# A change to a kernel

A Trainium2 kernel in Tile for eight cores. Each change is traced through the code before it is run; then its result is given, and at the end why.

## The inputs

From the reference program:

~~~python
D_MODEL = 1024
BATCH = 1
SEQ = 256
DEPTH = 2
HEAD_DIM = 64
NORM_EPS = 1e-6
A_HEADS = 8
A_WIDTH = A_HEADS * HEAD_DIM
A_PATTERNS = ((128, 1), (512, 4), (2048, 16))
A_ROT_DIMS = HEAD_DIM // 4
A_ROPE_THETA = 500000.0
B_Q_HEADS = 8
B_KV_HEADS = 2
B_Q_WIDTH = B_Q_HEADS * HEAD_DIM
B_KV_WIDTH = B_KV_HEADS * HEAD_DIM
B_ROPE_THETA = 10000.0
GRID_W = 64
Q_BLOCK = 128
IN_SPLITS = (A_WIDTH, A_WIDTH, A_WIDTH, B_Q_WIDTH, B_KV_WIDTH, B_KV_WIDTH, D_MODEL, D_MODEL)
IN_COLS = sum(IN_SPLITS)
IN_OFFSETS = tuple(int(v) for v in np.cumsum(IN_SPLITS)[:-1])
N_EXPERTS = 32
N_GROUPS = 4
EXPERTS_PER_GROUP = N_EXPERTS // N_GROUPS
TOP_K = 2
D_FF_EXPERT = D_MODEL // 2
MOE_BLOCK = 256
kernel_name = "hybrid_dilated_gqa_grouped_moe_block"
_drawn_inputs = setup_float32
def setup_float32(seed: int = 0) -> dict:
    key = jax.random.key(0)
    ks = jax.random.split(key, 18)
    def nrm(k, shape, scale):
        return jax.random.normal(k, shape, jnp.float32) * scale
    return {
        "x": nrm(ks[0], (BATCH, SEQ, D_MODEL), 1.0),
        "c": nrm(ks[1], (BATCH, D_MODEL), 1.0),
        "w_ada": nrm(ks[2], (DEPTH, D_MODEL, 6 * D_MODEL), 0.5 * D_MODEL ** -0.5),
        "b_ada": nrm(ks[3], (DEPTH, 6 * D_MODEL), 0.02),
        "g_mix": 1.0 + nrm(ks[4], (DEPTH, D_MODEL), 0.02),
        "w_in": nrm(ks[5], (DEPTH, D_MODEL, IN_COLS), D_MODEL ** -0.5),
        "qn_a": 1.0 + nrm(ks[6], (DEPTH, HEAD_DIM), 0.02),
        "kn_a": 1.0 + nrm(ks[7], (DEPTH, HEAD_DIM), 0.02),
        "qn_b": 1.0 + nrm(ks[8], (DEPTH, HEAD_DIM), 0.02),
        "kn_b": 1.0 + nrm(ks[9], (DEPTH, HEAD_DIM), 0.02),
        "w_pa": nrm(ks[10], (DEPTH, A_WIDTH, D_MODEL), A_WIDTH ** -0.5),
        "w_pb": nrm(ks[11], (DEPTH, B_Q_WIDTH, D_MODEL), B_Q_WIDTH ** -0.5),
        "w_out": nrm(ks[12], (DEPTH, D_MODEL, D_MODEL), D_MODEL ** -0.5),
        "g_ffn": 1.0 + nrm(ks[13], (DEPTH, D_MODEL), 0.02),
        "w_router": nrm(ks[14], (D_MODEL, N_EXPERTS), D_MODEL ** -0.5),
        "w_gate": nrm(ks[15], (DEPTH, N_EXPERTS, D_MODEL, D_FF_EXPERT), D_MODEL ** -0.5),
        "w_up": nrm(ks[16], (DEPTH, N_EXPERTS, D_MODEL, D_FF_EXPERT), D_MODEL ** -0.5),
        "w_down": nrm(ks[17], (DEPTH, N_EXPERTS, D_FF_EXPERT, D_MODEL), D_FF_EXPERT ** -0.5),
    }
def setup_float32(seed=0):
    import zlib
    import numpy as np
    out = dict(_drawn_inputs(seed))
    spreads = {}
    factors = {'g_mix': 5.549, 'qn_a': 8.0, 'kn_a': 5.848, 'qn_b': 8.0, 'kn_b': 5.854}
    for name, (base, spread) in spreads.items():
        noise = np.random.default_rng([zlib.crc32(name.encode()), seed]).standard_normal(out[name].shape)
        drawn = base * np.exp(spread * noise) if base else spread * noise
        out[name] = jnp.asarray(drawn.astype(out[name].dtype))
    for name, factor in factors.items():
        out[name] = (out[name] * factor).astype(out[name].dtype)
    return out
def setup_inputs():
    return {k: jnp.asarray(v).astype(jnp.bfloat16) for k, v in setup_float32(0).items()}
~~~

## The kernel

This version passes the check below. Parts that the changes do not touch are left out, as marked.

~~~python
import numpy as np
from concourse import mybir, bass
ACT = mybir.ActivationFunctionType
OP = mybir.AluOpType
AX = mybir.AxisListType
BF = mybir.dt.bfloat16
F32 = mybir.dt.float32
I32 = mybir.dt.int32
G = [list(range(8))]
ALL = ("core_a", "core_b", "hbm")
CAP = 64
LIM = 64
# ... lines 13 to 28 left out
def _consts():
    C = np.ones((128, 256), np.float32)
    S = np.zeros((128, 256), np.float32)
    RT = np.zeros((128, 128), np.float32)
    t = np.arange(256)
    def rot(base, half, theta, pos):
        fr = np.float32(theta) ** (-np.arange(half, dtype=np.float32) / np.float32(half))
        ang = pos.astype(np.float32)[:, None] * fr
        c, s = np.cos(ang), np.sin(ang)
        for i in range(half):
            a, b = base + i, base + half + i
            C[a], C[b] = c[:, i], c[:, i]
            S[a], S[b] = -s[:, i], s[:, i]
            RT[a, b] = RT[b, a] = 1.0
    rot(0, 8, 500000.0, t)
    rot(64, 16, 10000.0, t // 64)
    rot(96, 16, 10000.0, t % 64)
    BO = np.zeros((128, 128), np.float32)
# ... lines 47 to 53 stand in the diff
        mult += ((t[:, None] % d) == (t[None] % d)) & (np.abs(t[:, None] // d - t[None] // d) <= r)
    lm = np.where(mult > 0, np.log(np.maximum(mult, 1)), -1e30).astype(np.float32)
    import ml_dtypes
    b = ml_dtypes.bfloat16
    hi = lm.astype(b)
    lo = np.where(mult > 0, lm - hi.astype(np.float32), 0).astype(b)
    def tokmajor(m):
        return m.reshape(2, 128, 256).transpose(1, 0, 2).reshape(128, 512)
    U = np.triu(np.ones((128, 128)), 1).astype(b)
    iota = np.arange(1, CAP + 1, dtype=np.float32)
    iota = np.tile(np.where(iota <= LIM, iota, -1000.0), (128, 1)).astype(b)
    cb = np.concatenate([np.eye(128).astype(b), tokmajor(hi), tokmajor(lo), U, np.ones((128, 128)).astype(b), iota], 1)
    return cf, cb
def kernel(tc, ins, outs):
    nc = tc.nc
    V, A, T, P, SY = nc.vector, nc.scalar, nc.tensor, nc.gpsimd, nc.sync
    cf_np, cb_np = _consts()
    cf_d = nc.inline_tensor(cf_np, "cst_f")
    cb_d = nc.inline_tensor(cb_np, "cst_b")
    pid = SY.partition_id()
    pidv = V.partition_id()
    pida = A.partition_id()
    with (
        tc.sbuf_pool(name="cst", bufs=1) as cst,
        tc.sbuf_pool(name="wk", bufs=1) as wk,
        tc.sbuf_pool(name="wp", bufs=1) as wp,
        tc.sbuf_pool(name="ew", bufs=12) as ew,
        tc.psum_pool(name="ps", bufs=1) as psp,
# ... lines 82 to 98 stand in the diff
            hist = []
            def wload(out, in_):
                i = SY.dma_start(out=out, in_=in_)
                if len(hist) >= DEPTH:
                    tc.add_manual_dep(i.ins, hist[-DEPTH].ins.name, mybir.DependencyInfo(mybir.DependencyClass.Sync, mybir.DependencyReason.DATA), reason="throttle")
                hist.append(i)
                return i
            wada0 = ew.tile([128, 8, 2, 128], BF, name="wada0", tag="w")
            for j in (1, 0):
                wload(wada0[:, :, j, :], ins["w_ada"][0].rearrange("(p k) n -> p k n", k=8)[:, :, bass.ds(pid * 128 + j * 1024, 128)])
            cin = cst.tile([128, 8], BF, name="cin")
            A.dma_start(out=cin[:], in_=ins["c"][0].rearrange("(p k) -> p k", k=8))
            xin = cst.tile([128, 2, 128], BF, name="xin")
            A.dma_start(out=xin[:], in_=ins["x"][0].rearrange("(t p) d -> p t d", p=128))
            cb = cst.tile([128, cb_np.shape[1]], BF, name="cb")
            A.dma_start(out=cb[:, 0:128], in_=cb_d[:, 0:128])
            vin = cst.tile([20, 128], BF, name="vin")
            P.dma_start(out=vin[12:14, :], in_=ins["g_mix"][:, :])
            P.dma_start(out=vin[14:16, :], in_=ins["g_ffn"][:, :])
            P.dma_start(out=vin[16:18, 0:64], in_=ins["qn_a"][:, :])
            P.dma_start(out=vin[16:18, 64:128], in_=ins["qn_b"][:, :])
            P.dma_start(out=vin[18:20, 0:64], in_=ins["kn_a"][:, :])
            P.dma_start(out=vin[18:20, 64:128], in_=ins["kn_b"][:, :])
            SY.dma_start(out=vin[0:12, :], in_=ins["b_ada"][:, :].rearrange("l (j n) -> (l j) n", n=1024)[:, bass.ds(pid * 128, 128)])
            cf = cst.tile([128, cf_np.shape[1]], F32, name="cf")
            win = {}
            def load_win(l, part):
# ... lines 126 to 128 left out
                src = ins["w_in"][l].rearrange("(r p) n -> p r n", p=128)
# ... lines 130 to 141 left out
            wpp, wo = {}, {}
            def load_wp(l):
                w = wp.tile([128, 8, 128], BF, name="wpp", tag="wpp", bufs=2)
# ... lines 145 to 147 left out
                w2 = wp.tile([128, 8, 128], BF, name="wo", tag="wo", bufs=2)
# ... lines 149 to 151 left out
            def load_exp(l, e):
# ... lines 153 to 156 left out
                for tl, nm in ((g, "w_gate"), (u, "w_up"), (d, "w_down")):
                    src = ins[nm][l, e].rearrange("(r p) n -> p r n", p=128)
# ... lines 159 to 162 left out
            def load_ada(l):
                n = 2 if l == 0 else 3
                lo = 2048 if l == 0 else 0
# ... lines 166 to 188 left out
            identb = cb[:, 0:128]
            LMh = cb[:, 128:640].rearrange("p (t k) -> p t k", t=2)
            LMl = cb[:, 640:1152].rearrange("p (t k) -> p t k", t=2)
            Utri = cb[:, 1152:1280]
            onesb = cb[:, 1280:1408]
            Ct, St = cf[:, 0:256], cf[:, 256:512]
            RT, BO, identf = cf[:, 512:640], cf[:, 640:768], cf[:, 768:896]
            iotaS = cb[:, 1408:1408 + CAP]
            eps = cst.tile([128, 1], F32, name="eps")
            V.memset(eps[:], 1e-6)
            one = cst.tile([128, 1], F32, name="one")
# ... lines 200 to 207 left out
            vec = cst.tile([128, 20], F32, name="vec")
# ... lines 209 to 223 left out
            mod = {0: {}, 1: {}}
# ... lines 225 to 233 left out
            def ada_part(l, bank):
                if l == 0:
                    condr[0] = silu_c(cinr[:], 1, "r")
                nch = 4 if l == 0 else 6
                pp = ps(bank, [128, nch, 8, 2])
                for j in range(nch):
                    for s_ in range(8):
                        col = j * 1024 + s_ * 128
                        T.matmul(pp[:, j, s_, :], wadaB[l][col // 2048][:, col % 2048:col % 2048 + 128], condr[0][:, 0, :], start=True, stop=True)
                q = wk.tile([128, 8, nch], F32, name="adaq%d" % l)
                V.tensor_copy(q[:].rearrange("p s j -> p j s"), pp[:, :, :, 0])
                V.tensor_tensor(q[:].rearrange("p s j -> p j s"), q[:].rearrange("p s j -> p j s"), pp[:, :, :, 1], OP.add)
                rq = wk.tile([128, 8, nch], F32, name="adar%d" % l)
                collective(rq[:], q[:], "R p S f -> S p R f", "rearrange")
                m = cst.tile([128, nch], F32, name="mod%d" % l)
                V.tensor_reduce(m[:], rq[:].rearrange("p r j -> p j r"), AX.X, OP.add)
                o = 2 if l == 0 else 0
                V.tensor_tensor(m[:], m[:], vec[:, 6 * l + o:6 * l + 6], OP.add)
                for j in range(nch):
                    mod[l][o + j] = m[:, j:j + 1]
            gs = {}
            def mkgs(l, which):
                src = vec[:, (12 if which == 1 else 14) + l:(12 if which == 1 else 14) + l + 1]
                sc = mod[l][1 if which == 1 else 4]
                g_ = cst.tile([128, 1], F32, name="gs%d%d" % (l, which))
                V.scalar_tensor_tensor(g_[:], sc, 1.0, src, OP.add, OP.mult)
                gs[l, which] = g_[:]
            mkgs(0, 1)
            diag, wrs, shr, qcol = {}, {}, {}, {}
            wrf = cst.tile([128, 32], F32, name="wrf")
            V.tensor_copy(wrf[:], wrb[:])
            def prep(l):
                mkgs(l, 2)
                r = cst.tile([128, 160], F32, name="diag%d" % l)
                V.tensor_scalar(r[:, 0:128], identf, gs[l, 2], None, OP.mult)
                V.tensor_scalar(r[:, 128:160], wrf[:], gs[l, 2], None, OP.mult)
                diag[l] = r
                pr = ps(3, [128, 32])
                T.matmul(pr[:], mod[l][3].to_broadcast([128, 128]), wrf[:], start=True, stop=True)
                s = cst.tile([128, 32], F32, name="shr%d" % l)
                V.tensor_copy(s[:], pr[:])
                shr[l] = s
            def collective(dst, src, pat, kind="repeat"):
                with tc.collective(replica_groups=G, shared_outs=[dst], sems=1) as cc:
# ... lines 278 to 307 stand in the diff
                                T.matmul(pg[:, i, f * 64:(f + 1) * 64], wgt[:, r, f * 128:(f + 1) * 128], XT[:, r, e * 64:(e + 1) * 64], start=(r == 0), stop=(r == 7))
                    s_ = wk.tile([128, 256], F32, name="s_", tag="s_", bufs=2)
                    act(s_[:], pg[:, 0, :], ACT.Silu)
                    hd = wk.tile([128, 256], BF, name="hd", tag="hd", bufs=4)
                    V.tensor_tensor(hd[:], pg[:, 1, :], s_[:], OP.mult)
                    hid[e] = hd
# ... lines 314 to 328 stand in the diff
                                T.matmul(pY[64 * i:64 * i + 64, :], hid[e][:, f * 64:(f + 1) * 64], ewt[l, e][2][:, f, n * 512:(n + 1) * 512], start=(f == 0), stop=(f == 3))
# ... lines 330 to 336 stand in the diff
                            T.matmul(pc[:, h, :], Y[:, pr_, r * 128:(r + 1) * 128], PwT[:, pr_, :], start=(pr_ == 0), stop=(pr_ == 1))
                        g2 = sh2[:, r, 1:2]
                        if rnd:
                            V.scalar_tensor_tensor(p5[:, r, :], pc[:, h, :], g2, p5[:, r, :], OP.mult, OP.add)
                        elif h == 0:
                            V.tensor_scalar(p5[:, r, :], pc[:, h, :], g2, None, OP.mult)
# ... lines 343 to 357 stand in the diff
                V.tensor_tensor(p1[:, 513:514], mod[l][0], p1[:, 256:257], OP.subtract)
                V.tensor_copy(p1f[:, 257:259], pss[:])
# ... lines 360 to 378 stand in the diff
                    n = 0
                    for r in range(8):
                        for o in (0, 257):
# ... lines 382 to 416 stand in the diff
                    for r in range(8):
                        for o in (0, 257):
                            T.matmul(pvv[:, t, :], r1[:, r, o + t * 128:o + (t + 1) * 128], w[:, r, 256:384], start=(n == 0), stop=(n == 15))
                            n += 1
                psv = ps(7, [128, 1])
                n = 0
                for r in range(8):
# ... lines 424 to 440 stand in the diff
                    V.tensor_scalar(sg[:, i, :], sg[:, i, :], shg[:], -80.0, OP.add, OP.max)
# ... lines 442 to 599 stand in the diff
                    for e in range(4):
                        load_exp(1, e)
                r5 = wk.tile([128, 8, 256], BF, name="r5", tag="rA")
                if l == 0:
                    collective(r5[:], p5[:], "R p S f -> S p R f", "rearrange")
                    pz = ps(2, [128, 256])
                    for r in range(8):
                        T.matmul(pz[:], identb, r5[:, r, :], start=(r == 0), stop=(r == 7))
                    x3 = wk.tile([128, 256], F32, name="x", tag="x", bufs=2)
                    V.tensor_tensor(x3[:], pz[:], x[:], OP.add)
                    x = x3
                else:
                    pO = [ps(3 + t, [128, 128]) for t in range(2)]
                    for t in range(2):
                        T.matmul(pO[t][:], x[:, t * 128:(t + 1) * 128], identf, start=True, stop=False)
                    collective(r5[:], p5[:], "R p S f -> S p R f", "rearrange")
            p6 = wk.tile([128, 2, 128], BF, name="p6")
            for t in range(2):
# ... lines 618 to 624 stand in the diff
                (SY if t == 0 else A).dma_start(out=ov[:, t], in_=r6[:, :, t * 128:(t + 1) * 128])
        main(False)
        flag = cst.tile([128, 1], F32, name="flag")
        V.tensor_reduce(flag[:], cnt[:], AX.X, OP.max)
        flagi = cst.tile([128, 1], I32, name="flagi")
# ... lines 630 to 634 stand in the diff
~~~

## The check

Each version is built for the chip and then run in the instruction-level simulator with its race detector on. The run must end, and the outputs must be finite and agree with the reference within bounds. A version can fail by a data race, a semaphore race, a deadlock, NaN or inf, wrong values, a read of memory that it has not written, or a refusal by the build. The simulator fills memory that was never written with NaN and refuses most reads of bytes that still belong to an earlier tile. Tile gives a tile its slot at its first write; tiles of one tag take their slots in the order in which the code first writes them, while other ready work may be reordered; a deadlock over slots is found when the kernel is built. The race detector takes semaphore waits and drains, with what follows from them, as order. Queue order serves between TensorE's matmuls and transposes, except in the row-tile case below; on another engine it does not order a compute instruction's write after an earlier compute instruction's read, whatever the distance. It also counts as data races, when nothing orders them, two engines on one PSUM bank and 32-partition quadrant, reads included; two matmuls from different row tiles of one tiling mode into one bank and quadrant; and two Pool instructions in which different Q7 cores both read or both write the same 16 partitions, the cores being counted from each operand's start partition. A wait on an engine's compute instruction covers its earlier compute instructions. Most reads of SBUF or PSUM bytes last written under another tensor's name are refused, padding included.

## Change 1, to the kernel above

~~~diff
--- before.py
+++ after.py
@@ -47,7 +47,7 @@
     BO[:64, :64] = 1.0 / 64
     BO[64:, 64:] = 1.0 / 64
     ID = np.eye(128, dtype=np.float32)
-    cf = np.concatenate([C, S, RT, BO, ID], 1).astype(np.float32)
+    cf = np.concatenate([C, RT @ S, RT, BO, ID], 1).astype(np.float32)
     mult = np.zeros((256, 256), np.float32)
     for w, d in ((128, 1), (512, 4), (2048, 16)):
         r = w // (2 * d)
@@ -82,17 +82,20 @@
     ):
         def ps(i, shape, dt=F32):
             return psp.tile(shape, dt, name="b%d" % i, tag="b%d" % i)
-        seq = []
+        seq = {"t": None, "a": []}
+        def nodep(i, j, why):
+            tc.add_manual_dep(i.ins, j.ins.name, mybir.DependencyInfo(mybir.DependencyClass.NoSync, mybir.DependencyReason.DATA), reason=why)
         def act(*a, **k):
             i = A.activation(*a, **k)
-            return order(i)
-        def order(i):
-            if seq:
-                tc.add_manual_dep(i.ins, seq[-1].ins.name, mybir.DependencyInfo(mybir.DependencyClass.NoSync, mybir.DependencyReason.DATA), reason="table")
-            seq.append(i)
+            if seq["t"] is not None:
+                nodep(i, seq["t"], "table")
+            seq["a"].append(i)
             return i
         def table(name):
-            order(A.preload_act_table_set(name))
+            i = A.preload_act_table_set(name)
+            for j in seq["a"]:
+                nodep(i, j, "table")
+            seq["t"], seq["a"] = i, []
         table("natural_log_exp_and_others")
         cnt = cst.tile([128, 2], F32, name="cnt")
         def main(slow):
@@ -278,30 +281,27 @@
                     (recv,) = cc.sems
                     inc = cc.remote_dma_broadcast_einops(dst, src, remote_sem=recv, **{kind: pat})
                     cc.wait_inc(recv, inc, acquire=[dst])
-            def moe_pass(l, rnd, pm, rs2, wo4, r4, p5):
-                Pd = wk.tile([128, 2, 4, CAP], BF, name="Pd")
-                for t in range(2):
-                    for e in range(4):
-                        V.tensor_scalar(Pd[:, t, e, :], iotaS, pm[:, t, e:e + 1], rs2[:, t:t + 1], OP.is_equal, OP.mult)
+            def dispatch(pm, rs2, r4, t, pX):
+                Pd = wk.tile([128, 4, CAP], BF, name="Pd%d" % t)
+                for e in range(4):
+                    V.tensor_scalar(Pd[:, e, :], iotaS, pm[t][:, e:e + 1], rs2[t][:], OP.is_equal, OP.mult)
+                for r in range(8):
+                    T.matmul(pX[r // 2][:, r % 2, :], r4[t][:, r, 0:128], Pd[:].rearrange("p e s -> p (e s)"), start=(t == 0 and r % 2 == 0), stop=(t == 1), skip_group_check=True)
+            def moe_pass(l, rnd, pm, wo4, pX, p5):
                 XT = wk.tile([128, 8, 4 * CAP], BF, name="XT")
-                for q in range(4):
-                    pX = ps(2 + q, [128, 2, 256])
-                    for h in range(2):
-                        r = 2 * q + h
-                        for t in range(2):
-                            T.matmul(pX[:, h, :], r4[:, r, t * 128:(t + 1) * 128], Pd[:, t].rearrange("p e s -> p (e s)"), start=(t == 0), stop=(t == 1))
-                        s2 = sh2[:, r, 0:1]
-                        if h == 0:
-                            V.tensor_scalar(XT[:, r, :], pX[:, h, :], s2, None, OP.add)
-                        else:
-                            A.activation(XT[:, r, :], pX[:, h, :], ACT.Identity, bias=s2)
+                for r in range(8):
+                    s2 = sh2[:, r, 0:1]
+                    if r % 2 == 0:
+                        V.tensor_scalar(XT[:, r, :], pX[r // 2][:, 0, :], s2, None, OP.add)
+                    else:
+                        A.activation(XT[:, r, :], pX[r // 2][:, 1, :], ACT.Identity, bias=s2)
                 Pw = wk.tile([128, 2, 4, CAP], BF, name="Pw")
                 PwT = wk.tile([128, 2, 256], BF, name="PwT")
                 Y = wk.tile([128, 2, 1024], BF, name="Y")
                 hid = {}
                 for e in range(4):
                     g, u, d = ewt[l, e]
-                    pg = ps((6, 7, 0, 1)[e], [128, 2, 256])
+                    pg = ps((4, 5, 6, 7)[e], [128, 2, 256])
                     for i, wgt in enumerate((g, u)):
                         for f in range(4):
                             for r in range(8):
@@ -314,15 +314,15 @@
                     if e == 1:
                         for t in range(2):
                             for e_ in range(4):
-                                V.tensor_scalar(Pw[:, t, e_, :], iotaS, pm[:, t, e_:e_ + 1], wo4[:, t, e_:e_ + 1], OP.is_equal, OP.mult)
-                        pw_ps = ps(2, [128, 2, 256], BF)
+                                V.tensor_scalar(Pw[:, t, e_, :], iotaS, pm[t][:, e_:e_ + 1], wo4[t][:, e_:e_ + 1], OP.is_equal, OP.mult)
+                        pw_ps = ps(3, [128, 2, 256], BF)
                         for pr_ in range(2):
                             for t in range(2):
                                 T.transpose(pw_ps[:, pr_, t * 128:(t + 1) * 128], Pw[:, t, 2 * pr_:2 * pr_ + 2].rearrange("p e s -> p (e s)"), identb)
                         V.tensor_copy(PwT[:], pw_ps[:])
                 for pr_ in range(2):
                     for n in range(2):
-                        pY = ps((3, 4, 5, 2)[2 * pr_ + n], [128, 512])
+                        pY = ps((0, 1, 2, 3)[2 * pr_ + n], [128, 512])
                         for f in range(4):
                             for i in range(2):
                                 e = 2 * pr_ + i
@@ -330,7 +330,7 @@
                         V.tensor_copy(Y[:, pr_, n * 512:n * 512 + 256], pY[:, 0:256])
                         A.copy(Y[:, pr_, n * 512 + 256:n * 512 + 512], pY[:, 256:512])
                 for q in range(4):
-                    pc = ps((6, 7, 0, 1)[q], [128, 2, 256])
+                    pc = ps((4, 5, 6, 7)[q], [128, 2, 256])
                     for h in range(2):
                         r = 2 * q + h
                         for pr_ in range(2):
@@ -343,15 +343,18 @@
                         else:
                             A.activation(p5[:, r, :], pc[:, h, :], ACT.Copy, scale=g2)
             W1 = 518
-            W4 = 452
+            def half(t_):
+                return slice(t_ * 128, (t_ + 1) * 128)
+            def tmp(nm, n=256):
+                return wk.tile([128, n], F32, name=nm, tag="tmp%d" % n, bufs=8 if n == 256 else 6)
             for l in range(2):
                 p1f = wk.tile([128, W1 // 2], F32, name="p1")
                 p1 = p1f[:].bitcast(BF)
-                sq = wk.tile([128, 256], F32, name="sqx", tag="tmp", bufs=12)
+                sq = tmp("sqx")
                 A.activation(sq[:], x[:], ACT.Square)
                 pss = ps(7, [128, 2])
                 for t in range(2):
-                    T.matmul(pss[:, t:t + 1], sq[:, t * 128:(t + 1) * 128], one[:], start=True, stop=True)
+                    T.matmul(pss[:, t:t + 1], sq[:, half(t)], one[:], start=True, stop=True)
                 A.activation(p1[:, 0:256], x[:], ACT.Copy, scale=gs[l, 1])
                 V.scalar_tensor_tensor(p1[:, 257:513], x[:], gs[l, 1], p1[:, 0:256], OP.mult, OP.subtract)
                 V.tensor_copy(p1[:, 256:257], mod[l][0])
@@ -360,19 +363,26 @@
                 r1f = wk.tile([128, 8, W1 // 2], F32, name="r1", tag="rA")
                 collective(r1f[:], p1f[:], "R p f -> S p R f")
                 r1 = r1f[:].bitcast(BF)
+                qc = cst.tile([128, 1], F32, name="qc")
+                V.tensor_scalar(qc[:], vec[:, 16 + l:17 + l], 0.125, None, OP.mult)
+                tabs = []
+                for i, (src, sc_) in enumerate(((Ct, qc[:]), (St, qc[:]), (Ct, vec[:, 18 + l:19 + l]), (St, vec[:, 18 + l:19 + l]))):
+                    tb_ = wk.tile([128, 256], F32, name="tab%d" % i)
+                    A.activation(tb_[:], src, ACT.Copy, scale=sc_)
+                    tabs.append(tb_)
                 if l == 0:
                     ada_part(0, 2)
                     prep(0)
                 ssq = wk.tile([128, 2], F32, name="ssq")
                 V.tensor_reduce(ssq[:], r1f[:, :, 257:259].rearrange("p r t -> p t r"), AX.X, OP.add)
+                lnv = wk.tile([128, 2], F32, name="lnv")
+                act(lnv[:], ssq[:], ACT.Ln, scale=1.0 / 1024, bias=eps[:])
+                srt = wk.tile([128, 2], F32, name="srt")
+                act(srt[:], lnv[:], ACT.Exp, scale=0.5)
                 rst = wk.tile([128, 2], F32, name="rst")
-                act(rst[:], ssq[:], ACT.Ln, scale=1.0 / 1024, bias=eps[:])
-                act(rst[:], rst[:], ACT.Exp, scale=-0.5)
-                prb = ps(5, [128, 256])
-                for t in range(2):
-                    T.matmul(prb[:, t * 128:(t + 1) * 128], rst[:, t:t + 1].to_broadcast([128, 128]), identf, start=True, stop=True)
-                rb = wk.tile([128, 256], F32, name="rb")
-                A.copy(rb[:], prb[:])
+                act(rst[:], lnv[:], ACT.Exp, scale=-0.5)
+                ems = wk.tile([128, 2], F32, name="ems")
+                V.tensor_scalar(ems[:], ssq[:], 1e-6 / 1024, 1e-12, OP.mult, OP.add)
                 w = win[l]
                 def proj(bank, c0_):
                     p = ps(bank, [128, 257])
@@ -382,35 +392,39 @@
                             T.matmul(p[:], w[:, r, c0_:c0_ + 128], r1[:, r, o:o + 257], start=(n == 0), stop=(n == 15))
                             n += 1
                     return p
-                def headnorm(p, ncol, sc, nm):
-                    t1 = wk.tile([128, 256], F32, name="t1" + nm, tag="tmp", bufs=12)
-                    V.tensor_tensor(t1[:], p[:, 0:256], rb[:], OP.mult)
+                pq = proj(0, 0)
+                pbc = ps(5, [128, 2, 256])
+                for i, v_ in enumerate((srt, rst)):
+                    for t in range(2):
+                        T.matmul(pbc[:, i, half(t)], v_[:, t:t + 1].to_broadcast([128, 128]), identf, start=True, stop=True)
+                sB = wk.tile([128, 256], F32, name="sB")
+                A.copy(sB[:], pbc[:, 0, :])
+                pk = proj(1, 128)
+                def headnorm(p, bank, C_, S_, nm):
+                    pn = ps(bank, [128, 512])
+                    for t in range(2):
+                        T.matmul(pn[:, half(t)], ems[:, t:t + 1].to_broadcast([128, 128]), identf, start=(t == 0), stop=False, skip_group_check=True)
                     shc = wk.tile([128, 1], F32, name="shc" + nm)
                     V.tensor_copy(shc[:], p[:, 256:257])
-                    sqz = wk.tile([128, 256], F32, name="sqz" + nm, tag="tmp", bufs=12)
-                    A.activation(sqz[:], t1[:], ACT.Square, bias=shc[:])
-                    zq = wk.tile([128, 256], F32, name="zq" + nm, tag="tmp", bufs=12)
-                    V.tensor_scalar(zq[:], t1[:], shc[:], ncol, OP.add, OP.mult)
-                    pn = ps(6, [128, 512])
-                    T.matmul(pn[:, 0:256], BO, sqz[:], start=True, stop=True)
-                    T.matmul(pn[:, 256:512], RT, zq[:], start=True, stop=True)
-                    rs = wk.tile([128, 256], F32, name="rs" + nm, tag="tmp", bufs=12)
-                    act(rs[:], pn[:, 0:256], ACT.Ln, bias=eps[:])
+                    t1 = tmp("t1" + nm)
+                    V.scalar_tensor_tensor(t1[:], sB[:], shc[:], p[:, 0:256], OP.mult, OP.add)
+                    sqz = tmp("sqz" + nm)
+                    A.activation(sqz[:], t1[:], ACT.Square)
+                    u = tmp("u" + nm)
+                    V.tensor_tensor(u[:], t1[:], S_[:], OP.mult)
+                    ta = tmp("ta" + nm)
+                    P.tensor_tensor(ta[:], t1[:], C_[:], OP.mult)
+                    T.matmul(pn[:, 0:256], BO, sqz[:], start=False, stop=True, skip_group_check=True)
+                    T.matmul(pn[:, 256:512], RT, u[:], start=False, stop=False, skip_group_check=True)
+                    T.matmul(pn[:, 256:512], identf, ta[:], start=False, stop=True, skip_group_check=True)
+                    rs = tmp("rs" + nm)
+                    act(rs[:], pn[:, 0:256], ACT.Ln)
                     act(rs[:], rs[:], ACT.Exp, scale=-0.5)
-                    ta = wk.tile([128, 256], F32, name="ta" + nm, tag="tmp", bufs=12)
-                    V.tensor_tensor(ta[:], zq[:], Ct, OP.mult)
-                    tb = wk.tile([128, 256], F32, name="tb" + nm, tag="tmp", bufs=12)
-                    V.tensor_tensor(tb[:], pn[:, 256:512], St, OP.mult)
-                    V.tensor_tensor(ta[:], ta[:], tb[:], OP.add)
-                    o = wk.tile([128, 256], F32, name="o" + nm, tag="tmp", bufs=12)
-                    V.tensor_tensor(o[:], ta[:], rs[:], OP.mult)
+                    o = tmp("o" + nm)
+                    V.tensor_tensor(o[:], pn[:, 256:512], rs[:], OP.mult)
                     return o
-                qc = wk.tile([128, 1], F32, name="qc")
-                V.tensor_scalar(qc[:], vec[:, 16 + l:17 + l], 0.125, None, OP.mult)
-                pq = proj(0, 0)
-                pk = proj(1, 128)
-                qt = headnorm(pq, qc[:], 1, "q")
-                kt = headnorm(pk, vec[:, 18 + l:19 + l], 1, "k")
+                qt = headnorm(pq, 3, tabs[0], tabs[1], "q")
+                kt = headnorm(pk, 4, tabs[2], tabs[3], "k")
                 pvv = ps(2, [128, 2, 128])
                 for t in range(2):
                     n = 0
@@ -424,17 +438,62 @@
                     for o in (256, 513):
                         T.matmul(psv[:], w[:, r, 256:384], r1[:, r, o:o + 1], start=(n == 0), stop=(n == 15))
                         n += 1
+                SS = [ps(0, [128, 2, 256]), ps(1, [128, 2, 256])]
+                for t in range(2):
+                    T.matmul(SS[0][:, t, :], identb, LMh[:, t, :], start=(t == 0), stop=False, skip_group_check=True)
+                    T.matmul(SS[0][:, t, :], identb, LMl[:, t, :], start=False, stop=False, skip_group_check=True)
+                for t in range(2):
+                    T.matmul(SS[0][:, t, :], qt[0:64, half(t)], kt[0:64, :], start=False, stop=True, skip_group_check=True)
+                    T.matmul(SS[1][:, t, :], qt[64:128, half(t)], kt[64:128, :], start=(t == 0), stop=True, skip_group_check=True)
                 shv = wk.tile([128, 1], F32, name="shv")
-                V.tensor_copy(shv[:], psv[:])
                 vh = wk.tile([128, 2, 128], BF, name="vh")
                 vl = wk.tile([128, 2, 128], BF, name="vl")
                 for t in range(2):
                     A.activation(vh[:, t, :], pvv[:, t, :], ACT.Copy, scale=rst[:, t:t + 1])
                     V.scalar_tensor_tensor(vl[:, t, :], pvv[:, t, :], rst[:, t:t + 1], vh[:, t, :], OP.mult, OP.subtract)
-                pga = proj(3, 384)
-                pgb = proj(4, 512)
+                V.tensor_copy(shv[:], psv[:])
+                r2, r2f = [], []
+                for t in range(2):
+                    nm = wk.tile([128, 2], F32, name="nm%d" % t)
+                    pb = wk.tile([128, 2, 256], BF, name="pb%d" % t)
+                    pT = wk.tile([128, 2, 2, 128], BF, name="pT%d" % t)
+                    pp = ps(3 + t, [128, 2, 2, 128], BF)
+                    for h in range(2):
+                        V.tensor_reduce(nm[:, h:h + 1], SS[h][:, t, :], AX.X, OP.max, negate=True)
+                        act(pb[:, h, :], SS[h][:, t, :], ACT.Exp, bias=nm[:, h:h + 1])
+                        for k in range(2):
+                            T.transpose(pp[:, h, k, :], pb[:, h, half(k)], identb)
+                        (V.tensor_copy if h == 0 else A.copy)(pT[:, h], pp[:, h])
+                    py = ps((2, 7)[t], [128, 2, 128])
+                    for h in range(2):
+                        hs = slice(64 * h, 64 * h + 64)
+                        for k in range(2):
+                            T.matmul(py[hs, 1, :], onesb[:, 0:64], pT[:, h, k, :], start=(k == 0), stop=(k == 1))
+                    for h in range(2):
+                        hs = slice(64 * h, 64 * h + 64)
+                        for k in range(2):
+                            T.matmul(py[hs, 0, :], vh[:, k, hs], pT[:, h, k, :], start=(k == 0), stop=False)
+                            T.matmul(py[hs, 0, :], vl[:, k, hs], pT[:, h, k, :], start=False, stop=(k == 1))
+                    rd = tmp("rd%d" % t, 128)
+                    act(rd[:], py[:, 1, :], ACT.Ln)
+                    act(rd[:], rd[:], ACT.Exp, scale=-1.0)
+                    yt = tmp("yt%d" % t, 128)
+                    V.tensor_tensor(yt[:], py[:, 0, :], rd[:], OP.mult)
+                    p2f = wk.tile([128, 130], F32, name="p2%d" % t)
+                    p2 = p2f[:].bitcast(BF)
+                    V.tensor_copy(p2f[:, 128:129], mod[l][3])
+                    V.tensor_copy(p2f[:, 129:130], mod[l][5])
+                    A.activation(p2[:, 0:128], yt[:], ACT.Identity, bias=shv[:])
+                    V.scalar_tensor_tensor(p2[:, 128:256], yt[:], shv[:], p2[:, 0:128], OP.add, OP.subtract)
+                    rr = wk.tile([128, 8, 130], F32, name="r2%d" % t, tag="rB%d" % t)
+                    collective(rr[:], p2f[:], "R p f -> S p R f")
+                    r2f.append(rr)
+                    r2.append(rr[:].bitcast(BF))
+                rb = wk.tile([128, 256], F32, name="rb")
+                V.tensor_copy(rb[:], pbc[:, 1, :])
                 sg = wk.tile([128, 2, 256], F32, name="sg")
-                for i, p in enumerate((pga, pgb)):
+                for i in range(2):
+                    p = proj(5 + i, 384 + 128 * i)
                     shg = wk.tile([128, 1], F32, name="shg%d" % i)
                     V.tensor_copy(shg[:], p[:, 256:257])
                     V.tensor_tensor(sg[:, i, :], p[:, 0:256], rb[:], OP.mult)
@@ -442,158 +501,121 @@
                 act(sg[:], sg[:], ACT.Exp, scale=-1.0)
                 act(sg[:], sg[:], ACT.Ln, bias=one[:])
                 act(sg[:], sg[:], ACT.Exp, scale=-1.0)
-                SA = ps(0, [128, 2, 256])
-                SB = ps(1, [128, 2, 256])
-                for t in range(2):
-                    T.matmul(SA[:, t, :], identb, LMh[:, t, :], start=True, stop=False)
-                    T.matmul(SA[:, t, :], identb, LMl[:, t, :], start=False, stop=False)
-                    T.matmul(SA[:, t, :], qt[0:64, t * 128:(t + 1) * 128], kt[0:64, :], start=False, stop=True)
-                for t in range(2):
-                    T.matmul(SB[:, t, :], qt[64:128, t * 128:(t + 1) * 128], kt[64:128, :], start=True, stop=True)
-                nm = wk.tile([128, 2, 2], F32, name="nm")
-                pb = wk.tile([128, 2, 2, 256], BF, name="pb")
-                pT = wk.tile([128, 2, 2, 256], BF, name="pT")
-                for h, S_ in enumerate((SA, SB)):
-                    V.tensor_reduce(nm[:, h, :], S_[:], AX.X, OP.max, negate=True)
-                    for t in range(2):
-                        act(pb[:, h, t, :], S_[:, t, :], ACT.Exp, bias=nm[:, h, t:t + 1])
-                for h in range(2):
-                    pp = ps(6 + h, [128, 2, 256], BF)
-                    for t in range(2):
-                        for k in range(2):
-                            T.transpose(pp[:, k, t * 128:(t + 1) * 128], pb[:, h, t, k * 128:(k + 1) * 128], identb)
-                    if h == 0:
-                        V.tensor_copy(pT[:, h], pp[:])
-                    else:
-                        A.copy(pT[:, h], pp[:])
-                py = ps(2, [128, 256])
-                pd = ps(5, [128, 256])
-                for h in range(2):
-                    hs = slice(64 * h, 64 * h + 64)
-                    for k in range(2):
-                        T.matmul(py[hs, :], vh[:, k, hs], pT[:, h, k, :], start=(k == 0), stop=False)
-                        T.matmul(py[hs, :], vl[:, k, hs], pT[:, h, k, :], start=False, stop=(k == 1))
-                    for k in range(2):
-                        T.matmul(pd[hs, :], onesb[:, 0:64], pT[:, h, k, :], start=(k == 0), stop=(k == 1))
-                rd = wk.tile([128, 256], F32, name="rd", tag="tmp", bufs=12)
-                act(rd[:], pd[:], ACT.Ln)
-                act(rd[:], rd[:], ACT.Exp, scale=-1.0)
-                yt = wk.tile([128, 256], F32, name="yt", tag="tmp", bufs=12)
-                V.tensor_tensor(yt[:], py[:], rd[:], OP.mult)
-                p2f = wk.tile([128, 258], F32, name="p2")
-                p2 = p2f[:].bitcast(BF)
-                V.tensor_copy(p2f[:, 256:257], mod[l][3])
-                V.tensor_copy(p2f[:, 257:258], mod[l][5])
-                A.activation(p2[:, 0:256], yt[:], ACT.Identity, bias=shv[:])
-                V.scalar_tensor_tensor(p2[:, 256:512], yt[:], shv[:], p2[:, 0:256], OP.add, OP.subtract)
-                r2f = wk.tile([128, 8, 258], F32, name="r2", tag="rB")
-                collective(r2f[:], p2f[:], "R p f -> S p R f")
-                r2 = r2f[:].bitcast(BF)
                 if l == 0:
-                    ada_part(1, 5)
+                    ada_part(1, 7)
                     mkgs(1, 1)
                     prep(1)
                 sh2 = wk.tile([128, 8, 2], F32, name="sh2")
-                V.tensor_copy(sh2[:], r2f[:, :, 256:258])
-                pA = ps(3, [128, 256])
-                pB = ps(4, [128, 256])
-                n = 0
-                for r in range(8):
-                    for o in (0, 256):
-                        T.matmul(pA[:], wpp[l][0:64, r, :], r2[0:64, r, o:o + 256], start=(n == 0), stop=(n == 15))
-                        T.matmul(pB[:], wpp[l][64:128, r, :], r2[64:128, r, o:o + 256], start=(n == 0), stop=(n == 15))
-                        n += 1
-                m1 = wk.tile([128, 256], F32, name="m1", tag="tmp", bufs=12)
-                V.tensor_tensor(m1[:], pA[:], sg[:, 0, :], OP.mult)
-                m2 = wk.tile([128, 256], F32, name="m2", tag="tmp", bufs=12)
-                V.tensor_tensor(m2[:], pB[:], sg[:, 1, :], OP.mult)
-                V.tensor_tensor(m1[:], m1[:], m2[:], OP.add)
-                p3 = wk.tile([128, 512], BF, name="p3")
-                A.copy(p3[:, 0:256], m1[:])
-                V.tensor_tensor(p3[:, 256:512], m1[:], p3[:, 0:256], OP.subtract)
-                r3 = wk.tile([128, 8, 512], BF, name="r3", tag="rA")
-                collective(r3[:], p3[:], "R p f -> S p R f")
-                po = ps(0, [128, 256])
-                n = 0
-                for r in range(8):
-                    for o in (0, 256):
-                        T.matmul(po[:], wo[l][:, r, :], r3[:, r, o:o + 256], start=(n == 0), stop=(n == 15))
-                        n += 1
+                V.tensor_copy(sh2[:], r2f[0][:, :, 128:130])
+                r3t = wk.tile([128, 2, 8, 256], BF, name="r3", tag="rA")
+                r3 = []
+                for t in range(2):
+                    pAB = [ps((0, 2)[t], [128, 128]), ps((1, 3)[t], [128, 128])]
+                    n = 0
+                    for r in range(8):
+                        for o in (0, 128):
+                            for i in range(2):
+                                T.matmul(pAB[i][:], wpp[l][64 * i:64 * i + 64, r, :], r2[t][64 * i:64 * i + 64, r, o:o + 128], start=(n == 0), stop=(n == 15))
+                            n += 1
+                    m1 = tmp("m1", 128)
+                    V.tensor_tensor(m1[:], pAB[0][:], sg[:, 0, half(t)], OP.mult)
+                    m2 = tmp("m2", 128)
+                    V.tensor_tensor(m2[:], pAB[1][:], sg[:, 1, half(t)], OP.mult)
+                    V.tensor_tensor(m1[:], m1[:], m2[:], OP.add)
+                    p3 = wk.tile([128, 256], BF, name="p3%d" % t)
+                    V.tensor_copy(p3[:, 0:128], m1[:])
+                    V.tensor_tensor(p3[:, 128:256], m1[:], p3[:, 0:128], OP.subtract)
+                    collective(r3t[:, t], p3[:], "R p f -> S p R f")
+                    r3.append(r3t[:, t])
                 x2 = wk.tile([128, 256], F32, name="x", tag="x", bufs=2)
-                V.scalar_tensor_tensor(x2[:], po[:], mod[l][2], x[:], OP.mult, OP.add)
+                r4, r4f = [], []
+                for t in range(2):
+                    po = ps(4 + t, [128, 128])
+                    n = 0
+                    for r in range(8):
+                        for o in (0, 128):
+                            T.matmul(po[:], wo[l][:, r, :], r3[t][:, r, o:o + 128], start=(n == 0), stop=(n == 15))
+                            n += 1
+                    V.scalar_tensor_tensor(x2[:, half(t)], po[:], mod[l][2], x[:, half(t)], OP.mult, OP.add)
+                    sq2 = tmp("sq2", 128)
+                    A.activation(sq2[:], x2[:, half(t)], ACT.Square)
+                    pf = ps(6 + t, [128, 162])
+                    T.matmul(pf[:, 0:160], x2[:, half(t)], diag[l][:], start=True, stop=True)
+                    T.matmul(pf[:, 160:161], sq2[:], one[:], start=True, stop=True)
+                    p4f = wk.tile([128, 129], F32, name="p4%d" % t)
+                    p4 = p4f[:].bitcast(BF)
+                    if t == 0:
+                        V.tensor_copy(p4f[:, 97:129], shr[l][:])
+                    A.copy(p4[:, 0:128], pf[:, 0:128])
+                    V.tensor_copy(p4f[:, 64:97], pf[:, 128:161])
+                    W4 = 129 if t == 0 else 97
+                    rr = wk.tile([128, 8, W4], F32, name="r4%d" % t, tag="rB%d" % t)
+                    collective(rr[:], p4f[:, 0:W4], "R p f -> S p R f")
+                    r4f.append(rr)
+                    r4.append(rr[:].bitcast(BF))
                 x = x2
-                sq2 = wk.tile([128, 256], F32, name="sqx", tag="tmp", bufs=12)
-                A.activation(sq2[:], x[:], ACT.Square)
-                pf = ps(1, [128, 2, 162])
-                for t in range(2):
-                    T.matmul(pf[:, t, 0:160], x[:, t * 128:(t + 1) * 128], diag[l][:], start=True, stop=True)
-                for t in range(2):
-                    T.matmul(pf[:, t, 160:161], sq2[:, t * 128:(t + 1) * 128], one[:], start=True, stop=True)
-                p4f = wk.tile([128, W4 // 2], F32, name="p4")
-                p4 = p4f[:].bitcast(BF)
-                V.tensor_copy(p4f[:, 194:226], shr[l][:])
-                A.copy(p4[:, 0:256].rearrange("p (t d) -> p t d", t=2), pf[:, :, 0:128])
-                V.tensor_copy(p4f[:, 128:194].rearrange("p (t d) -> p t d", t=2), pf[:, :, 128:161])
-                r4f = wk.tile([128, 8, W4 // 2], F32, name="r4", tag="rB")
-                collective(r4f[:], p4f[:], "R p f -> S p R f")
-                r4 = r4f[:].bitcast(BF)
-                lg = wk.tile([128, 98], F32, name="lg")
-                V.tensor_reduce(lg[:], r4f[:, :, 128:226].rearrange("p r t -> p t r"), AX.X, OP.add)
-                lgv = lg[:, 0:66].rearrange("p (t e) -> p t e", t=2)
-                rs2 = wk.tile([128, 2], F32, name="rs2")
-                act(rs2[:], lgv[:, :, 32], ACT.Ln, scale=1.0 / 1024, bias=eps[:])
-                act(rs2[:], rs2[:], ACT.Exp, scale=-0.5)
-                lo_ = wk.tile([128, 2, 32], F32, name="lo_")
-                for t in range(2):
-                    V.scalar_tensor_tensor(lo_[:, t, :], lgv[:, t, 0:32], rs2[:, t:t + 1], lg[:, 66:98], OP.mult, OP.add)
-                mx = wk.tile([128, 2], F32, name="mx")
-                V.tensor_reduce(mx[:], lo_[:], AX.X, OP.max)
-                V.tensor_tensor(lo_[:], lo_[:], mx[:].unsqueeze(2).to_broadcast([128, 2, 32]), OP.subtract)
-                pe = wk.tile([128, 2, 32], F32, name="pe")
-                act(pe[:], lo_[:], ACT.Exp)
+                shl = wk.tile([128, 32], F32, name="shl")
+                V.tensor_reduce(shl[:], r4f[0][:, :, 97:129].rearrange("p r t -> p t r"), AX.X, OP.add)
+                pX = [ps(i, [128, 2, 256]) for i in range(4)]
+                rs2, wo4, pm, selb = [], [], [], []
+                wtmp = []
+                for t in range(2):
+                    lg = wk.tile([128, 33], F32, name="lg%d" % t)
+                    V.tensor_reduce(lg[:], r4f[t][:, :, 64:97].rearrange("p r t -> p t r"), AX.X, OP.add)
+                    rs = wk.tile([128, 1], F32, name="rs2%d" % t)
+                    act(rs[:], lg[:, 32:33], ACT.Ln, scale=1.0 / 1024, bias=eps[:])
+                    act(rs[:], rs[:], ACT.Exp, scale=-0.5)
+                    rs2.append(rs)
+                    lo_ = wk.tile([128, 32], F32, name="lo%d" % t)
+                    V.scalar_tensor_tensor(lo_[:], lg[:, 0:32], rs[:], shl[:], OP.mult, OP.add)
+                    mx = wk.tile([128, 1], F32, name="mx%d" % t)
+                    V.tensor_reduce(mx[:], lo_[:], AX.X, OP.max, negate=True)
+                    pe = wk.tile([128, 32], F32, name="pe%d" % t)
+                    act(pe[:], lo_[:], ACT.Exp, bias=mx[:])
+                    t8 = wk.tile([128, 4, 8], F32, name="t8%d" % t)
+                    pe8 = pe[:].rearrange("p (g e) -> p g e", e=8)
+                    for i in range(4):
+                        V.max(t8[:, i, :], pe8[:, i, :])
+                    sc = wk.tile([128, 4], F32, name="sc%d" % t)
+                    V.tensor_tensor(sc[:], t8[:, :, 0], t8[:, :, 1], OP.add)
+                    smx = wk.tile([128, 1], F32, name="smx%d" % t)
+                    V.tensor_reduce(smx[:], sc[:], AX.X, OP.max)
+                    gsel = wk.tile([128, 4], F32, name="gsel%d" % t)
+                    V.tensor_scalar(gsel[:], sc[:], smx[:], None, OP.is_equal)
+                    sel = wk.tile([128, 4, 8], F32, name="sel%d" % t)
+                    V.tensor_tensor(sel[:], pe8, t8[:, :, 1:2].to_broadcast([128, 4, 8]), OP.is_ge)
+                    sb_ = wk.tile([128, 32], BF, name="selb%d" % t)
+                    V.tensor_tensor(sb_[:].rearrange("p (g e) -> p g e", e=8), sel[:], gsel[:].unsqueeze(2).to_broadcast([128, 4, 8]), OP.mult)
+                    selb.append(sb_)
+                    pp_ = ps(4 + t, [128, 32])
+                    T.matmul(pp_[:], Utri, sb_[:], start=True, stop=(t == 0))
+                    if t:
+                        T.matmul(pp_[:], onesb, selb[0][:], start=False, stop=True)
+                    pm_ = wk.tile([128, 4], F32, name="pm%d" % t)
+                    V.scalar_tensor_tensor(pm_[:], pp_[:, bass.ds(pidv * 4, 4)], 1.0, sb_[:, bass.ds(pidv * 4, 4)], OP.add, OP.mult)
+                    pm.append(pm_)
+                    dispatch(pm, rs2, r4, t, pX)
+                    wtmp.append((pe, smx))
                 table("silu_and_others")
-                t8 = wk.tile([128, 8, 8], F32, name="t8")
-                pe8 = pe[:].rearrange("p t (g e) -> p (t g) e", e=8)
-                for i in range(8):
-                    V.max(t8[:, i, :], pe8[:, i, :])
-                sc = wk.tile([128, 2, 4], F32, name="sc")
-                V.tensor_tensor(sc[:].rearrange("p t g -> p (t g)"), t8[:, :, 0], t8[:, :, 1], OP.add)
-                smx = wk.tile([128, 2], F32, name="smx")
-                V.tensor_reduce(smx[:], sc[:], AX.X, OP.max)
-                rsm = wk.tile([128, 2], F32, name="rsm")
-                V.reciprocal(rsm[:], smx[:])
-                gsel = wk.tile([128, 2, 4], F32, name="gsel")
-                V.tensor_tensor(gsel[:], sc[:], smx[:].unsqueeze(2).to_broadcast([128, 2, 4]), OP.is_equal)
-                sel = wk.tile([128, 8, 8], F32, name="sel")
-                V.tensor_tensor(sel[:], pe8, t8[:, :, 1:2].to_broadcast([128, 8, 8]), OP.is_ge)
-                V.tensor_tensor(sel[:], sel[:], gsel[:].rearrange("p t g -> p (t g)").unsqueeze(2).to_broadcast([128, 8, 8]), OP.mult)
-                selv = sel[:].rearrange("p (t g) e -> p t (g e)", t=2)
-                so = wk.tile([128, 2, 4], F32, name="so")
-                V.tensor_copy(so[:], selv[:, :, bass.ds(pidv * 4, 4)])
-                wo4 = wk.tile([128, 2, 4], F32, name="wo4")
-                V.tensor_copy(wo4[:], pe[:, :, bass.ds(pidv * 4, 4)])
-                for t in range(2):
-                    V.tensor_scalar(wo4[:, t, :], wo4[:, t, :], rsm[:, t:t + 1], None, OP.mult)
-                sob = wk.tile([128, 2, 4], BF, name="sob")
-                V.tensor_copy(sob[:], so[:])
-                pp_ = ps(7, [128, 2, 4])
-                T.matmul(pp_[:, 0, :], Utri, sob[:, 0, :], start=True, stop=True)
-                T.matmul(pp_[:, 1, :], Utri, sob[:, 1, :], start=True, stop=False)
-                T.matmul(pp_[:, 1, :], onesb, sob[:, 0, :], start=False, stop=True)
-                pm = wk.tile([128, 2, 4], F32, name="pm")
-                V.scalar_tensor_tensor(pm[:], pp_[:, 0:2, :], 1.0, so[:], OP.add, OP.mult)
+                for t in range(2):
+                    rsm = wk.tile([128, 1], F32, name="rsm%d" % t)
+                    V.reciprocal(rsm[:], wtmp[t][1][:])
+                    w4 = wk.tile([128, 4], F32, name="wo4%d" % t)
+                    V.tensor_scalar(w4[:], wtmp[t][0][:, bass.ds(pidv * 4, 4)], rsm[:], None, OP.mult)
+                    wo4.append(w4)
                 p5 = wk.tile([128, 8, 256], BF, name="p5")
-                moe_pass(l, 0, pm, rs2, wo4, r4, p5)
+                moe_pass(l, 0, pm, wo4, pX, p5)
                 if slow:
                     for rnd in range(1, ROUNDS):
-                        V.tensor_scalar(pm[:], pm[:], -float(LIM), None, OP.add)
-                        moe_pass(l, rnd, pm, rs2, wo4, r4, p5)
+                        pX = [ps(i, [128, 2, 256]) for i in range(4)]
+                        for t in range(2):
+                            V.tensor_scalar(pm[t][:], pm[t][:], -float(LIM), None, OP.add)
+                            dispatch(pm, rs2, r4, t, pX)
+                        moe_pass(l, rnd, pm, wo4, pX, p5)
                 else:
-                    selb = wk.tile([128, 2, 32], BF, name="selb")
-                    V.tensor_copy(selb[:], selv)
-                    pcn = ps(2, [128, 32])
+                    pcn = ps(4, [128, 32])
                     for t in range(2):
-                        T.matmul(pcn[:], onesb, selb[:, t, :], start=(t == 0), stop=(t == 1))
+                        T.matmul(pcn[:], onesb, selb[t][:], start=(t == 0), stop=(t == 1))
                     V.tensor_reduce(cnt[:, l:l + 1], pcn[:], AX.X, OP.max)
                 table("natural_log_exp_and_others")
                 if l == 0:
@@ -618,7 +640,7 @@
                 for r in range(8):
                     T.matmul(pO[t][:], r5[:, r, t * 128:(t + 1) * 128], identb, start=False, stop=(r == 7))
                 (V.tensor_copy if t == 0 else A.copy)(p6[:, t, :], pO[t][:])
-            r6 = wk.tile([128, 8, 256], BF, name="r6", tag="rB")
+            r6 = wk.tile([128, 8, 256], BF, name="r6", tag="rA")
             collective(r6[:], p6[:].rearrange("p t d -> p (t d)"), "R p f -> S p R f")
             ov = outs[0][0].rearrange("(t p) (r d) -> p t r d", p=128, d=128)
             for t in range(2):
@@ -630,5 +652,5 @@
         V.tensor_copy(flagi[:], flag[:])
         rv = nc.values_load(flagi[0:1, 0:1], min_val=0, max_val=256)
         with tc.If(rv > LIM, name="overflow"):
-            del seq[:]
+            seq["t"], seq["a"] = None, []
             main(True)
~~~

### Trace

1. Hunks in order.
- `_consts`: the second block of `cf` becomes `RT @ S`.
- `seq`, `nodep`, `act`, `table`: the ACT chain becomes a star around each table load.
- `dispatch` is split out of `moe_pass`; `Pd0`/`Pd1`; `pX` on banks 0-3; `pg` and `pc` on 4-7, `pY` on 0-3, `pw_ps` on 3.
- Tags `tmp256` (8 buffers) and `tmp128` (6) replace `tmp` (12).
- `qc`, `tabs`, `lnv`, `srt`, `ems`, `pbc` (bank 5), `sB`; `headnorm` on banks 3 and 4 with a Pool multiply.
- `SS` on banks 0, 1; attention per token half: `pp` 3/4, `py` 2/7, `p2`, tags `rB0`/`rB1`; gate projections on 5/6.
- `ada_part(1, 7)`; `r3t` in `rA`; `pAB` on 0-3, `po` 4/5, `pf` 6/7; per-half router; `pcn` bank 4.
- `r6` moves to `rA`; `seq` is reset as a dictionary.

2. Is the rotation still the same? The old form is z·C + (RT z)·S. The new one sends u = t1·gain·(RT S) through RT. RT is a symmetric swap of partners, so row a gets t1[b]·gain[b]·S[a], which equals (RT z)[a]·S[a]. Rows outside the rotated dims have zero in both. `T.matmul(pn[:, 256:512], identf, ta[:], ...)` adds z·C. It closes.

3. Is the norm the same? `t1` is now `sB*shc + p`, that is the old t1 divided by rst. Its mean square is the old one times v, where v = ssq/1024 + 1e-6. The eps term must be 1e-6·v = ssq·1e-6/1024 + 1e-12, which is `ems`. The matmul of `ems` broadcast against `identf` puts token n's value in column n on all 128 rows. Dividing by the root cancels the scale, and Ln needs no bias. Values agree.

4. PSUM bits in `pn`. t=0 has `start=True` over 128 rows and columns 0:128. The Trainium skill's PSUM page states that this clears the bits of the whole 2 KiB bank on the written quadrants. t=1 with `start=False` overwrites columns 128:256; BO then adds on 0:256; RT overwrites 256:512 and identf adds. Could RT come before the start? RT waits for `u`, hence `t1`, `sB`, and an earlier ACT copy out of `pbc`; the `ems` matmuls need only `ems` and the bank, and stand earlier in the code. Closed for the order written.

5. `pbc`: four single matmuls, each `start=True, stop=True`; a later start clears bits, not data, and nothing accumulates there. `sB` reads row 0 and `rb` row 1; bank 5 is next written by `proj(5, 384)`, after `rb` in the code. Bank released in order.

6. `SS[0]`: LMh at t=0 starts; t=1 LMh overwrites cleared columns 256:512; LMl adds; then qt·kt adds on both halves. `SS[1]`: t=0 starts, t=1 overwrites. Row tiles: `qt[0:64]` goes only to bank 0 and `qt[64:128]` only to bank 1, so two different row tiles of the 64-row mode never share a bank. The same test on `pAB`: i=0 uses bank 0 or 2, i=1 bank 1 or 3. Clean.

7. Attention, t=0: `pp` takes bank 3 after `pn` of q is read by `o`; `py` takes bank 2 after `vh`/`vl` read `pvv`. t=1: bank 4 after k's `pn`, bank 7 after `shv` reads `psv`. In `py`, do the starts damage sums? Per h, quadrants 0-1 or 2-3: the denominator runs k=0 start, k=1 stop, closed; only then does the numerator start, run vh, vl, vh, vl and stop. The denominator's data stays. `pT[:, h, k, :]` is keys by 128 queries, matching `vh[:, k, hs]`. Sound.

8. Two engines on one bank: V reduces `SS[0][:, 1, :]` while ACT may read `SS[0][:, 0, :]`; both views are of one tile, and Tile serialises two engines on one bank within a tensor. V and ACT on `pp` and `pf` are the same case.

9. Operands. `P.tensor_tensor(ta, t1, C_)` has three SBUF tiles from partition 0, so no PSUM operand reaches Pool and each core keeps its 16 partitions. `t1`, `o`, `vl`, `yt` and `pm_` each have one PSUM tensor and one from SBUF. `pm_` reads `pp_[:, bass.ds(pidv * 4, 4)]`: core 7 reads 28:32 of 32 columns. In bounds.

10. Layout of the collectives. `p2f` is 130 floats: 128 hold 256 bf16, then mod3 and mod5, all written before sending. `sh2` takes 128:130 of `r2f[0]`. `p4f`: 64 floats for 128 bf16, 64:97 from `pf[:, 128:161]` (33 columns, of which 160 is the square sum), 97:129 from `shr` at t=0. At t=1 columns 97:129 stay unwritten; is NaN sent? W4 = 97 and the source is `p4f[:, 0:W4]`, so no. `shl` reads only `r4f[0]`. Slots: `r40` and `r41` reuse `rB0`/`rB1` after `pAB` and `sh2` have read `r2`; their reads stay within their own rows.

11. `r3t` gets two collectives into its halves, at byte offsets 0 and 4096 of 8192 per partition. `rA` held `r1` (8288 bytes), last read by the gate projections, and both sends hang on `sg`, which hangs on those. Is a peer able to write half 1 while this core still reads `r1`? The collective declares `shared_outs=[dst]`, and Tile must gate it on the slot; how it does so for a slice is not printed. Half 1 also comes after half 0 in the code. `r6` follows `r5` in `rA`: `p6` already needs every `r5` matmul, so no cycle.

12. Dispatch. r=0,t=0 starts bank 0; r=1,t=0 overwrites cleared columns 256:512; t=1 adds on both. Middle: r=4 starts bank 2. Last: r=7,t=1 adds on bank 3. r=0 and r=1 wait for the same operands and stand in that order. While `pX` holds 0-3, `pp_` uses 4 and 5, free after `po`. `pw_ps` on bank 3 needs `XT`, which `pg` needed before. `pY` on 0-3, then slow rounds take new `pX` tiles after the `Y` copies. No slot waits on a later user.

13. Counting: t=0 uses Utri·sel0; t=1 adds onesb·sel0, so positions continue across halves. Slicing 4 columns after the matmul equals the old slice before it. `pe = exp(lo - max)` matches through `negate=True`. Slow rounds subtract LIM from both `pm` tiles before each dispatch, and `Pw` follows with the same `pm`.

14. Tables. Each `act` depends on the latest table, each table on all acts since the previous one. Every interval has acts: Exp and Ln before the silu load, four Silu after it; so tables are chained through them. Square, Copy and Identity stand outside, and the Trainium skill's ScalarE page lists cheap functions as filler of every set, with relu and copy named; Square and Identity are not named there. The slow path begins with the last set loaded, natural log and exp.

15. Tags. `tmp256` has 13 tiles per layer; `sqx` frees early, q's temporaries free as `o` is made; at most `oq` stays with k's six. `tmp128` has ten in sequence, never more than a few alive. Growth: tabs 4 KiB and `sB` 1 KiB against 12 KiB of `tmp` becoming 11; the total cannot be formed, as pieces are left out.

16. No fault followed through to a failure. The riskiest new access is the second collective into `r3t[:, t]`, closed by its dependence on `sg` and, for the peers, by `shared_outs=[dst]`; next is the bank-wide clear behind `start=(t == 0 and r % 2 == 0)`, closed by step 12. The forecast is a pass, with the slice handling and unseen lines as the remaining doubt.

Verdict before the run: it passes the check (chance of passing: 73 in 100).

### Result

The version passed the check.

## Why change 1 passed

A near version read memory that it had not written, or went out of bounds:

~~~text
concourse.bass_interp.WorkerFailure: Worker process crashed during simulation: 1 (exit code 1), 4 (exit code 1), 5 (exit code 1), 6 (exit code 1)
Worker 1 raised RuntimeError: Attempt to read data for sbuf tensor p40_866 (id: 125) accessed memory that's partially uninitialized
(The other workers' errors are in this exception's `raised`, and on stderr.)
~~~

From that version to this one:

~~~diff
--- before.py
+++ after.py
@@ -543,5 +543,5 @@
                     T.matmul(pf[:, 0:160], x2[:, half(t)], diag[l][:], start=True, stop=True)
                     T.matmul(pf[:, 160:161], sq2[:], one[:], start=True, stop=True)
-                    p4f = wk.tile([128, 130], F32, name="p4%d" % t)
+                    p4f = wk.tile([128, 129], F32, name="p4%d" % t)
                     p4 = p4f[:].bitcast(BF)
                     if t == 0:
@@ -549,5 +549,5 @@
                     A.copy(p4[:, 0:128], pf[:, 0:128])
                     V.tensor_copy(p4f[:, 64:97], pf[:, 128:161])
-                    W4 = 130 if t == 0 else 98
+                    W4 = 129 if t == 0 else 97
                     rr = wk.tile([128, 8, W4], F32, name="r4%d" % t, tag="rB%d" % t)
                     collective(rr[:], p4f[:, 0:W4], "R p f -> S p R f")
~~~

The easiest place to break is the router packet `p4f`, whose columns are filled by up to three separate writes and then sent in one slice. `A.copy(p4[:, 0:128], pf[:, 0:128])` fills floats 0 to 63. `V.tensor_copy(p4f[:, 64:97], pf[:, 128:161])` fills 64 to 96. At t=0 only, `V.tensor_copy(p4f[:, 97:129], shr[l][:])` fills 97 to 128. So 129 floats are written at t=0 and 97 at t=1.

`W4 = 129 if t == 0 else 97` makes `collective(rr[:], p4f[:, 0:W4], ...)` send exactly those. The receiving reads agree: `64:97` from both halves and `97:129` from `r4f[0]` alone.

The near version used 130 and 98, so the send read float 129 at t=0, which nothing writes. Its message names `p40_866`, the t=0 tile, as partially uninitialized. At t=1 its 98 would have taken in float 97, likewise unwritten; no message shows that send.

The deciding rule is the check's: most reads of bytes the version has not written are refused, including the read this send makes of its source. Column 161 of `pf` is also never written, and no copy reads it.

The trace in hindsight. The forecast was right. Step 10 decided it: it counted 64, 33 and 32 floats, saw that t=1 leaves 97:129 unwritten and matched `p4f[:, 0:W4]` to that, which is where the near version failed.

Two details of the trace are false, and neither changes the forecast. Step 14 says that the ScalarE page does not name Identity, but that page lists relu, copy, identity and abs as filler of every set; only Square is not named as filler. Step 3 calls `sB*shc + p` the old `t1` divided by rst, but the old `t1` was `p` times `rb` without `shc`; the new value is the old `t1` plus `shc`, divided by rst, and the algebra after it holds for that sum.

Step 11 rested on unprinted handling of a slice in `shared_outs`, step 14 on the unlisted membership of Square in the table sets, and step 15 left the space total open. The passing run settles the build's space and slots, and that the simulator found no race on `rA`; it says nothing about the chip. Step 16 named the second `r3t` collective as riskiest, while the near version failed at the packet width.

To carry over. When a packet assembled by several partial writes changes its width, add up the written columns for each loop trip and compare the sum with the slice that the send reads, including trips where one write is conditional.
